# Transformer block: state-space and top-64 indexed attention mixing, gated feed-forward, two norms

A Trainium2 kernel in Tile, and a series of changes to it. Each change is traced through the code, then its result is given.

Weights stream in halves: `load` starts a DMA into `raw`, `fetch` splits the half into a rounded part and a remainder, and `next_half` hands the halves out in order. In `ws_tile` and the value loop TensorE forms each product with `mm3`, three matmuls on these parts, into two rotating `acc` banks, and ScalarE or VectorE evacuates each result. `ws_tile` and the value loop call `pump()` after every step, which resumes the generators in `background` (state-space scan, indexer, GLU input) so that their instructions are emitted between the projections. Tile derives the waits from the tile accesses. A tile that shares a tag gets its slot at its first write, once an earlier tile in that slot has met its last access; `issue_after` adds ordering on one engine.

## The inputs

The reference program's inputs, by name, type and shape:

~~~text
x: float32 [1, 256, 2048]
w_in: float32 [1, 2048, 3664]
ssm_a_re: float32 [1, 64, 64]
ssm_a_im: float32 [1, 64, 64]
ssm_log_dt: float32 [1, 64]
ssm_b_re: float32 [1, 64, 64, 16]
ssm_b_im: float32 [1, 64, 64, 16]
ssm_c_re: float32 [1, 64, 16, 64]
ssm_c_im: float32 [1, 64, 16, 64]
ssm_d: float32 [1, 64, 16]
w_glu: float32 [1, 1024, 1024]
b_glu: float32 [1, 1024]
w_out: float32 [1, 2048, 2048]
ln1_g: float32 [1, 2048]
ln1_b: float32 [1, 2048]
w_up: float32 [1, 2048, 5632]
w_gate: float32 [1, 2048, 5632]
conv_w: float32 [1, 3, 5632]
conv_b: float32 [1, 5632]
w_down: float32 [1, 5632, 2048]
ln2_g: float32 [1, 2048]
ln2_b: float32 [1, 2048]
~~~

## The kernel

This version passes the check below. Parts that the changes do not touch are left out, as marked.

~~~python
import math
from contextlib import ExitStack
import numpy as np
import concourse.bass as bass
import concourse.tile as tile
from concourse import mybir
from concourse._compat import with_exitstack
F32 = mybir.dt.float32
F32R = mybir.dt.float32r
I32 = mybir.dt.int32
AF = mybir.ActivationFunctionType
ALU = mybir.AluOpType
AX = mybir.AxisListType
PSUM = bass.MemoryType.PSUM
P = 128
S = 256
D = 2048
NF = 44
ALPHA = 2.0 ** 0.25
EPS = 1e-5
NEG = -1e30
OUT = -3e38
MAGIC = 1.5 * 2.0 ** 23
N_KEEP = 64
SCALE = 128.0 ** -0.5
WARM = 16
SSM_FROM = 6
LEAD = 5
LAG = 5
PACE = 4
BY_DMA = range(0)
PRM = {}
# ... lines 33 to 37 left out
NPRM = _o
CST = {}
# ... lines 40 to 44 left out
NCST = _o
CST_FIRST = CST["twice"][0]
def _constants():
    c = np.zeros((P, NCST), np.float32)
    def put(name, a):
        o, w = CST[name]
        c[:, o:o + w] = a
# ... lines 52 to 67 left out
def block_kernel(ctx: ExitStack, tc: tile.TileContext, x_t, x_n, prm_d, cst_d, ssm_d, w_u_d, w_in_d, w_kw_d, w_v_d,
                 w_glu_d, w_out_d, w_up_d, w_gate4_d, w_gate_d, w_down_d, ln_d, out_d):
    nc = tc.nc
    V, A, G, T = nc.vector, nc.scalar, nc.gpsimd, nc.tensor
    def pool(name, bufs=1, **kw):
        return tc.tile_pool(name=name, bufs=bufs, **kw)
# ... lines 74 to 97 left out
    def load():
        src = halves[state["next"]]
        raw = wraw.tile([P, 1024], F32, name="raw")
        nc.sync.dma_start(out=raw[:, :src.shape[1]], in_=src)
        n = state["next"]
        raws.append((raw, src.shape[1], special.get(n), src if n in BY_DMA else None))
        state["next"] += 1
    def fetch():
        with tc.high_priority():
# ... lines 107 to 109 left out
            h = own[0]() if own else wh.tile([P, 1024], F32R, name="wh")
            A.activation(h[:, :w], raw[:, :w], AF.Copy)
            l = own[1]() if own else wl.tile([P, 1024], F32R, name="wl")
# ... lines 113 to 117 left out
        ready.append((h, l))
    def next_half():
        while len(ready) < state["ahead"] and state["next"] < len(halves):
            fetch()
        return ready.pop(0)
    background = []
    def add_bg(gen, every):
        background.append([gen, every, 0])
    def pump():
        for job in list(background):
            job[2] += 1
            if job[2] >= job[1]:
                job[2] = 0
                if next(job[0], "end") == "end":
                    background.remove(job)
    def drain(gen=None):
        for job in list(background):
            if gen is None or job[0] is gen:
                for _ in job[0]:
                    pass
                background.remove(job)
    tables = []
    def in_turn(*args, **kw):
        if tables:
            with tc.issue_after(tables[-1]):
                ins = A.activation(*args, **kw)
        else:
            ins = A.activation(*args, **kw)
        tables.append(ins.ins)
    def split(h, l, src):
        A.activation(h, src, AF.Copy)
        V.tensor_sub(l, src, h.bitcast(F32))
    def mm3(out, lh, rh, start, stop):
        T.matmul(out, lhsT=lh[0], rhs=rh[0], start=start, stop=False)
        T.matmul(out, lhsT=lh[1], rhs=rh[0], start=False, stop=False)
        return T.matmul(out, lhsT=lh[0], rhs=rh[1], start=False, stop=stop).ins
    def act_tiles(what):
        return [ahl.tile([P, 4, 2, S], F32R, name=f"{what}{j}", tag=f"hl{j}") for j in range(4)]
    def both_parts(tiles):
        return [(t[:, :, 0, :], t[:, :, 1, :]) for t in tiles]
    def wide_half(out, half, tiles, kh):
        def passes(low):
            for k in range(8):
                r = tiles[(kh * 8 + k) // 4][:, k % 4]
                yield low, half[low][:, k * P:(k + 1) * P], r[:, 0] if low else r
        steps = list(passes(1)) + list(passes(0)) if kh else list(passes(0)) + list(passes(1))
        for i, (low, w, r) in enumerate(steps):
            ins = T.matmul(out[:, 0] if low else out, lhsT=w, rhs=r, start=kh == 0 and i == 0, stop=kh == 1 and i == 15)
        return ins.ins
    def add_parts(t, hi, lo):
        A.activation(t, lo, AF.Copy)
        V.tensor_tensor(t, t, hi, op=ALU.add)
    def kt_of(tiles, kt):
        h, l = tiles[kt // 4]
        return h[:, kt % 4, :], l[:, kt % 4, :]
    prm = const.tile([P, NPRM], F32, name="prm")
    cst = const.tile([P, NCST], F32, name="cst")
# ... lines 175 to 181 left out
    raw_b = st.tile([P, 2, 512], F32, name="raw_b", tag="t3")
    raw_c = proj.tile([P, 2, 512], F32, name="raw_c", tag="kv")
    xraw = [proj.tile([P, 1024], F32, name=f"xraw{j}", tag=("qi0", "qi1", "q0", "q1")[j]) for j in range(4)]
    def load_x(j, c=slice(0, 1024)):
        with tc.high_priority():
            nc.sync.dma_start(out=xraw[j][:, c], in_=x_t[:, j * 1024 + c.start:j * 1024 + c.stop])
            h, l = (t[:, c.start // S:c.stop // S] for t in xt[j])
            split(h, l, xraw[j][:, c].rearrange("p (a b) -> p a b", b=S))
    def load_some(t, src, lo, hi):
        nc.sync.dma_start(out=t[:, lo:hi], in_=src[:, lo:hi])
# ... lines 192 to 194 left out
    def by_pieces(n):
        with tc.high_priority():
            raw, h, l = wraw.tile([P, 1024], F32, name="raw"), wh.tile([P, 1024], F32R, name="wh"), wl.tile([P, 1024], F32R, name="wl")
        ready.append((h, l))
        for c in pieces:
            yield
            with tc.high_priority():
                load_some(raw, halves[n], c.start, c.stop)
                split(h[:, c], l[:, c], raw[:, c])
# ... lines 204 to 208 left out
    for c in pieces:
        load_x(0, c)
        next(first_halves[0], None)
    for g in first_halves[1:]:
        for _ in pieces:
            next(g, None)
    load_some(prm, prm_d, PRM["d"][0], NPRM)
    for c in pieces:
# ... lines 217 to 223 left out
    def pc(name, i=None):
        o, w = PRM[name]
        return prm[:, o:o + w] if i is None else prm[:, o + i:o + i + 1]
    def cc(name, i=None):
        o, w = CST[name]
        return cst[:, o:o + w] if i is None else cst[:, o + i:o + i + 1]
    ident = cc("ident")
    ps = pre.enter_context(pool("ps", space=PSUM))
    def acc_tile():
        return ps.tile([P, 512], F32, name="acc", bufs=2)
    def misc_tile():
        return ps.tile([P, 512], F32, name="misc", bufs=2)
    pb = ExitStack()
    psb = pb.enter_context(pool("psb", space=PSUM))
    warm = st.tile([P, 1024], mybir.dt.bfloat16, name="warm", tag="ustk")[:, :512]
    V.memset(warm, 1.0)
    wp = misc_tile()
    for _ in range(WARM):
        T.matmul(wp, lhsT=warm[:, :P], rhs=warm, start=True, stop=True)
    last_mm = []
    def ws_tile(evac, m=P):
        acc = acc_tile()[:m, :S]
        for kt in range(16):
            if kt % 8 == 0:
                half = next_half()
            c = (kt % 8) * m
            last_mm[:] = [mm3(acc, (half[0][:, c:c + m], half[1][:, c:c + m]), kt_of(xt, kt), kt == 0, kt == 15)]
            pump()
        with tc.high_priority():
            return evac(acc)
    evacs = []
    def proj_tile(name, t=None):
        if t is None:
            t = proj.tile([P, S], F32, name=name)
        evacs.append(ws_tile(lambda acc: A.activation(t, acc[:, :S], AF.Copy)).ins)
        return t
    def proj_four(name, where=proj):
        t = where.tile([P, 4, S], F32, name=name)
        return [proj_tile(name, t[:, i]) for i in range(4)]
    ut, yt, hs = [], [], {}
    def u_tile(ct, acc):
        t = proj.tile([P, 2, P], F32, name=f"u{ct}")
        A.activation(t.rearrange("p two k -> p k two"), acc.rearrange("p (k two) -> p k two", two=2), AF.Copy)
        ut.append(t)
    bu = psb.tile([P, 2, 2, 512], F32, name="bu")
    accs = [a[:, :S] for a in [acc_tile(), acc_tile()] + [bu[:, i, j] for i in range(2) for j in range(2)]]
    for n in range(12):
        q, pair = divmod(n, 3)
        half = next_half()
        if n == 5:
            load_some(cst, cst_d, 0, CST_FIRST)
# ... lines 275 to 278 left out
        for t in range(2):
            for k in range(4):
                c = slice((4 * t + k) * P, (4 * t + k + 1) * P)
                mm3(accs[2 * pair + t], (half[0][:, c], half[1][:, c]), kt_of(xt, 4 * q + k), q == 0 and k == 0, q == 3 and k == 3)
        if q == 3:
            with tc.high_priority():
                for t in range(2):
                    u_tile(2 * pair + t, accs[2 * pair + t])
    first_loads.close()
    sc = ExitStack()
    ssmc = sc.enter_context(pool("ssmc"))
    bt = ssmc.tile([P, 8, 2, 2, P], F32, name="bt")
    cbd = [ssmc.tile([P, 32, 32], F32, name=f"cbd{i}") for i in range(4)]
    dfull = ssmc.tile([P, 8, 4, 32], F32, name="dfull")
    f2 = ssmc.tile([P, 32], F32, name="f2")
    r2 = ssmc.tile([P, 32], F32, name="r2")
    tab = [ssmc.tile([P, 2, 512], F32, name=n) for n in ("cos0", "sin0")]
    def by_pair(out, a, bi, row):
        for s_ in range(2):
            for ch in range(4):
                i = bi * 8 + ch * 2 + s_
                ins = A.activation(out[:, s_, ch * 128:(ch + 1) * 128], row, AF.Copy, scale=a[:, i:i + 1])
        return ins.ins
    def angles(bi, c, s):
        by_pair(c, f2, bi, cc("iota"))
        V.tensor_scalar(s, c, MAGIC, MAGIC, op0=ALU.add, op1=ALU.subtract)
        V.tensor_tensor(c, c, s, op=ALU.subtract)
        in_turn(s, c, AF.Sin, scale=2.0 * math.pi)
        A.activation(c, c, AF.Abs)
        in_turn(c, c, AF.Sin, scale=-2.0 * math.pi, bias=cc("halfpi"))
        return tables[-1]
    small = [at.tile([P, w // 32, 32], F32, name=f"small{i}", tag=t, bufs=n)
             for t, w, n in (("rel", 512, 2), ("score", S, 2), ("kbdl", 512, 1)) for i in range(n)]
    small = [t[:, i] for t in small for i in range(t.shape[1])]
    def t32(dt=F32):
        t = small.pop(0)
        return t if dt == F32 else t.bitcast(dt)
    def tt(a, b, op, o=None):
        o = t32() if o is None else o
        V.tensor_tensor(o, a, b, op=op)
        return o
    def ts(a, s1, op0, s2=None, op1=None, o=None):
        o = t32() if o is None else o
        if op1 is None:
            V.tensor_scalar(o, a, s1, None, op0=op0)
        else:
            V.tensor_scalar(o, a, s1, s2, op0=op0, op1=op1)
        return o
    def stt(a, s, b, op0, op1, o=None):
        o = t32() if o is None else o
        V.scalar_tensor_tensor(o, a, s, b, op0=op0, op1=op1)
        return o
    def round_of(a, k):
        y = ts(a, k, ALU.mult)
        return ts(y, MAGIC, ALU.add, MAGIC, ALU.subtract, y)
# ... lines 334 to 383 left out
    def bc(a):
        return a.unsqueeze(2).broadcast_to([P, 32, 16])
    work = {}
    for what, u_, v_ in (("b", st.tile([P, 2, 32, 16], F32, name="uvB", tag="t5"), st.tile([P, 2, 32, 16], F32, name="oB", tag="t1a")),
                         ("c", proj.tile([P, 2, 32, 16], F32, name="uvC", tag="q0"), proj.tile([P, 2, 32, 16], F32, name="oC", tag="q1"))):
        work[what] = u_, [v_[:, 0], v_[:, 1]]
    def cmul(what, ra, xa, rb, xb, op, o=None):
        uv, free = work[what]
        V.tensor_tensor(uv[:, 0], xa, bc(ra), op=ALU.mult)
        V.tensor_tensor(uv[:, 1], xb, bc(rb), op=ALU.mult)
        if o is None:
            o = free.pop(0)
        V.tensor_tensor(o, uv[:, 0], uv[:, 1], op=op)
        return o
# ... lines 398 to 400 left out
    def blockdiag(dst, src):
        for g in range(2):
            ins = A.activation(dst[:, :, g * 16:g * 16 + 16], src, AF.Copy, scale=cc("mg", g))
        return ins.ins
    bbd = [st.tile([P, 32, 2, 32], F32, name=f"bbd{i}", tag=("cs", "t12b")[i]) for i in range(2)]
    bA = cmul("b", fr, b_re, fi, b_im, ALU.subtract)
    blockdiag(bbd[0][:, :, 0, :], bA)
    bB = cmul("b", frs, b_im, fis, b_re, ALU.add)
    blockdiag(bbd[1][:, :, 0, :], bB)
    bC = cmul("b", ar, bA, ai, bB, ALU.subtract, b_re)
    blockdiag(bbd[0][:, :, 1, :], bC)
    bD = cmul("b", ar, bB, ai, bA, ALU.add, b_im)
    last_b = blockdiag(bbd[1][:, :, 1, :], bD)
    with tc.issue_after(last_b):
        last_angle = angles(0, *tab)
    for ct in range(8):
        tp = misc_tile()
        for h in range(2):
            for ri in range(2):
                k = (h * 2 + ri) * P
                pr = ct * 4 + h * 2
                T.transpose(tp[:, k:k + P], bbd[ri][:, pr:pr + 2].rearrange("p a b c -> p (a b c)"), ident)
        A.activation(bt[:, ct].rearrange("p a b c -> p (a b c)"), tp, AF.Copy)
    def direct():
        with tc.issue_after(last_wl[0]):
            V.tensor_tensor(cn, c_im, bc(nsg), op=ALU.mult)
            own = [(cbd[0], c_re), (cbd[1], cn), (cbd[2], cmul("c", ar, c_re, ai, cn, ALU.add)),
                   (cbd[3], cmul("c", ar, cn, ai, c_re, ALU.subtract))]
        for dst, src in own:
            with tc.issue_after(last_angle):
                blockdiag(dst, src)
            yield
        dp = misc_tile()
        for ct in range(8):
            for q in range(4):
                o = dp[32 * q:32 * q + 32, ct * 32:ct * 32 + 32]
                pr = ct * 4 + q
                T.matmul(o, lhsT=bbd[0][:, pr, 0, :], rhs=cbd[0][:, pr, :], start=True, stop=False)
                T.matmul(o, lhsT=bbd[1][:, pr, 0, :], rhs=cbd[1][:, pr, :], start=False, stop=True)
            yield
        dm = proj.tile([P, 8, 32], F32, name="dm", tag="kw")
        V.tensor_tensor(dm, cc("m32").unsqueeze(1).broadcast_to([P, 8, 32]),
                        pc("d").unsqueeze(2).broadcast_to([P, 8, 32]), op=ALU.mult)
        V.tensor_tensor(dm, dm, dp[:, :256].rearrange("p (a b) -> p a b", b=32), op=ALU.add)
        for q in range(4):
            A.activation(dfull[:, :, q, :], dm, AF.Copy, scale=cc("mq", q))
    def ssm_in(bi):
        ustk = st.tile([P, 2, 2, P], F32, name="ustk")
        for c in range(2):
            for h in range(2):
                for sd in range(2):
                    q = 2 * h + sd
                    for e in range(2):
                        r = 64 * sd + 32 * e
                        nc.sync.dma_start(out=ustk[r:r + 32, c, h, :], in_=ut[2 * bi + c][32 * q:32 * q + 32, 1 - e, :])
        def t4(name):
            return st.tile([P, 2, 512], F32, name=name)
        if bi == 0:
            c, s = tab
        else:
            cs = st.tile([P, 2, 2, 512], F32, name="cs")
            c, s = cs[:, 0], cs[:, 1]
            angles(bi, c, s)
        dec = t4("dec")
        with tc.issue_after(last_angle):
            by_pair(dec, r2, bi, cc("after0"))
        yield
        bu = psb.tile([P, 2, 2, 512], F32, name="bu")
# ... lines 469 to 481 left out
        else:
            t12 = st.tile([P, 2, 2, 512], F32, name="t12b")
# ... lines 484 to 501 left out
    def ssm_out(bi):
        hv = hs[bi]
        yp = misc_tile().rearrange("p (c e k) -> p c e k", c=2, e=2)
        for c_ in range(2):
            ct = 2 * bi + c_
            dd = st.tile([P, P], F32, name="dd")
            with tc.issue_after(last_angle):
                A.activation(dd, ident, AF.Copy, scale=pc("d", ct))
            for e in (1, 0):
                lead = dd if e else dfull[:, ct].rearrange("p a b -> p (a b)")
                T.matmul(yp[:, c_, e, :], lhsT=lead, rhs=ut[ct][:, e, :], start=True, stop=False)
                yield
                k1 = 1 - e
                for ri in range(2):
                    for q in range(4):
                        k = (c_ * 2 + q // 2) * 128
                        T.matmul(yp[32 * q:32 * q + 32, c_, e, k1:], lhsT=cbd[k1 * 2 + ri][:, ct * 4 + q, :],
                                 rhs=hv[ri][:, q % 2, k:k + 128 - k1], start=False, stop=ri == 1)
                    yield
        for c_ in range(2):
            y = proj.tile([P, S], F32, name=f"y{2 * bi + c_}", tag=f"u{2 * bi + c_}")
            A.activation(y.rearrange("p (k e) -> p e k", e=2), yp[:, c_], AF.Copy)
            yt.append(y)
        yield
    def ssm():
        yield from ssm_in(0)
        yield from direct()
        for bi in range(4):
            for _ in range(PACE):
                yield
            if bi < 3:
                yield from ssm_in(bi + 1)
            for _ in range(PACE):
                yield
            yield from ssm_out(bi)
    ssm_job = ssm()
    for ct in range(6, 8):
        if ct == SSM_FROM:
            add_bg(ssm_job, 1)
        ws_tile(lambda acc: u_tile(ct, acc))
    def index_four(name, low_tag):
        parts = [proj.tile([P, 4, S], F32R, name=name + n, tag=tag) for n, tag in (("h", name), ("l", low_tag))]
        tiles = [(parts[0][:, i], parts[1][:, i]) for i in range(4)]
        for h, l in tiles:
            ws_tile(lambda acc: split(h, l, acc[:, :S]))
        return tiles
    qit = index_four("qi0", "qi0l") + index_four("qi1", "q1")
    kw = proj.tile([P, S], F32, name="kw")[0:80]
    ws_tile(lambda acc: A.activation(kw, acc, AF.Copy), m=80)
    kbd = []
    wi = [proj.tile([P, 16], F32, name=f"wi{b}") for b in range(2)]
    nm = []
    def indexer():
        for e in range(2):
            own = cc("mg")[:, e:e + 1]
            A.activation(kbd[0][:, e], kps[:, :S], AF.Copy, scale=own)
            V.scalar_tensor_tensor(kbd[1][:, e], kps[:, :S], own, kbd[0][:, e].bitcast(F32), op0=ALU.mult, op1=ALU.subtract)
        for b in range(2):
            A.activation(wi[b], kps[:, S + b * 128 + 64:S + b * 128 + 80], AF.Copy, scale=1.0 / 32.0)
        yield
        banks = psb.tile([P, 2, 2, 512], F32, name="ibanks", tag="bu")
        for b in range(2):
            w = 128 * (b + 1)
            score = at.tile([P, S], F32, name="score", bufs=2)
            for g in range(4):
                rel = []
                for hp in (2 * g, 2 * g + 1):
                    bank = banks[:, hp // 2 % 2, hp % 2]
                    out = bank[:, :2 * w].rearrange("p (e s) -> p e s", e=2)
                    (qh, ql), (kh, kl) = (t[:, b * 128:(b + 1) * 128] for t in qit[hp]), (t[:, :, 0:w] for t in kbd)
                    for i, (q, k) in enumerate(((qh, kh), (ql, kh), (qh, kl))):
                        with tc.issue_after(last_mm[0]):
                            T.matmul(out, lhsT=q, rhs=k, start=i == 0, stop=i == 2)
                        if i:
                            yield
                    t = at.tile([P, 512], F32, name="rel", bufs=2)
                    A.activation(t[:, :2 * w], bank[:, :2 * w], AF.Relu)
                    rel.append(t)
                for hp in (2 * g, 2 * g + 1):
                    for e in range(2):
                        hd = 2 * hp + e
                        V.scalar_tensor_tensor(score[:, :w], rel[hp % 2][:, e * w:(e + 1) * w],
                                               wi[b][:, hd:hd + 1], cc("cm")[:, S - w:] if hd == 0 else score[:, :w],
                                               op0=ALU.mult, op1=ALU.add)
            m8 = at.tile([P, 8], F32, name="m8", bufs=2)
            for r in range(N_KEEP // 8):
                V.max(m8, score[:, :w])
                V.match_replace(score[:, :w], m8, score[:, :w], OUT)
            V.tensor_scalar(score[:, :w], score[:, :w], OUT * 0.5, NEG, op0=ALU.is_gt, op1=ALU.mult)
            V.tensor_tensor(score[:, :w], score[:, :w], cc("nd")[:, S - w:], op=ALU.add)
            nm.append(score)
    kv = proj.tile([P, 4, S], F32, name="kv")
    kt_ = [proj_tile("k0", kv[:, 0])]
    kp = acc_tile()
    T.matmul(kp[:, :S], lhsT=cc("twice")[0:64, :], rhs=kw[0:64, :], start=True, stop=True)
    for b in range(2):
        T.transpose(kp[:, S + b * 128:S + b * 128 + 80], kw[:, b * 128:(b + 1) * 128], ident[0:80, 0:80])
    kps = at.tile([P, 512], F32, name="kps", tag="rel", bufs=2)
    with tc.high_priority():
        A.activation(kps[:, :S], kp[:, :S], AF.Copy)
        for b in range(2):
            bs = slice(S + b * 128, S + b * 128 + 80)
            A.activation(kps[:, bs], kp[:, bs], AF.Copy)
    while 3 not in hs:
        next(ssm_job)
    kbd.append(st.tile([P, 2, S], F32R, name="kbdh", tag="ustk"))
    kbd.append(at.tile([P, 2, S], F32R, name="kbdl"))
    index_job = indexer()
    add_bg(index_job, 4)
    kt_ += [proj_tile("k1", kv[:, 1])]
    vt = [kv[:, 2 + b] for b in range(2)]
    accs = [acc_tile() for _ in range(2)]
    for n in range(4):
        half = next_half()
        for kt, b in [(kt, b) for kt in range(4) for b in range(2)] if 0 < n < 3 else [(kt, b) for b in range(2) for kt in range(4)]:
            c = kt * S
            xh, xl = kt_of(xt, 4 * n + kt)
            tk = slice(b * 128, (b + 1) * 128)
            last_mm[:] = [mm3(accs[b][:, :S], (xh[:, tk], xl[:, tk]), (half[0][:, c:c + S], half[1][:, c:c + S]),
                              4 * n + kt == 0, 4 * n + kt == 15)]
            pump()
            if 4 * n + kt == 15:
                with tc.high_priority():
                    A.activation(vt[b], accs[b][:, :S], AF.Copy)
    qt = proj_four("q0")
    drain(ssm_job)
    sc.close()
    post = pre.enter_context(pool("post"))
    class Attend:
        def __init__(self, c, b):
            self.c, self.b, self.w = c, b, 128 * (b + 1)
        def scores(self):
            c, b, w = self.c, self.b, self.w
            self.e4 = e4 = post.tile([P, 4, w], F32, name=f"e4{b}", bufs=2)
            self.mx = mx = post.tile([P, 4], F32, name="mx", bufs=4)
            nh = 512 // w
            for g0 in range(0, 4, nh):
                lp = misc_tile()
                for g in range(g0, g0 + nh):
                    T.matmul(lp[:, (g - g0) * w:(g - g0 + 1) * w], lhsT=qt[4 * c + g][:, b * 128:(b + 1) * 128],
                             rhs=kt_[c][:, 0:w], start=True, stop=True)
                for g in range(g0, g0 + nh):
                    hd = c * 4 + g
                    V.scalar_tensor_tensor(e4[:, g], lp[:, (g - g0) * w:(g - g0 + 1) * w], SCALE * 2.0 ** (hd + 1),
                                           nm[b][:, :w], op0=ALU.mult, op1=ALU.add)
            V.tensor_reduce(mx, e4, axis=AX.X, op=ALU.max)
            V.tensor_tensor(mx, mx, cc("nslope")[:, c * 4:c * 4 + 4], op=ALU.mult)
        def weights(self):
            e4 = self.e4
            sm = post.tile([P, 4], F32, name="sm", bufs=2)
            for g in range(4):
                in_turn(e4[:, g], e4[:, g], AF.Exp, scale=2.0 ** -(self.c * 4 + g + 1), bias=self.mx[:, g:g + 1],
                        accum_out=sm[:, g:g + 1])
            rs = post.tile([P, 4], F32, name="rs", bufs=2)
            V.reciprocal(rs, sm)
            for g in range(4):
                V.tensor_scalar(e4[:, g], e4[:, g], rs[:, g:g + 1], None, op0=ALU.mult)
        def turn(self):
            self.pt = []
            for sb in range(self.b + 1):
                tp = misc_tile()
                for g in range(4):
                    T.transpose(tp[:, g * 128:(g + 1) * 128], self.e4[:, g, sb * 128:(sb + 1) * 128], ident)
                t = post.tile([P, 512], F32, name="pt", bufs=3)
                A.activation(t, tp, AF.Copy)
                self.pt.append(t)
        def values(self):
            c, b = self.c, self.b
            op = misc_tile()
            for sb in range(b + 1):
                T.matmul(op, lhsT=vt[sb][:, c * 128:(c + 1) * 128], rhs=self.pt[sb], start=sb == 0, stop=sb == b)
            tk = slice(b * 128, (b + 1) * 128)
            h, l = mix[2 + c]
            split(h[:, :, tk], l[:, :, tk], op.rearrange("p (a b) -> p a b", a=4))
    a00, a10, a01, a11 = (Attend(c, b) for b in range(2) for c in range(2))
    yh4 = [st.tile([P, 4, S], F32R, name=f"yh{i}", tag=("t1a", "t2a")[i]) for i in range(2)]
    yl4 = [st.tile([P, 4, S], F32R, name=f"yl{i}", tag=("t3", "t5")[i]) for i in range(2)]
    yh, yl = ([t[i // 4][:, i % 4] for i in range(8)] for t in (yh4, yl4))
    mix = [None, None, (post.tile([P, 4, S], F32R, name="mixh"), post.tile([P, 4, S], F32R, name="mixl")), None]
    def glu_in():
        for i in range(8):
            with tc.issue_after(evacs[-1]):
                in_turn(yt[i], yt[i], AF.Gelu)
            split(yh[i], yl[i], yt[i])
            yield
    add_bg(glu_in(), 1)
    qt += proj_four("q1", post)
    drain()
    pb.close()
    pso = pre.enter_context(pool("pso", space=PSUM))
    hl_tiles = act_tiles("mix")
    hl = both_parts(hl_tiles)
    mix = [hl[0], hl[1], mix[2], hl[3]]
    def glu_products(acc, half, kts):
        for kt in kts:
            mm3(acc[:, :S], (half[0][:, kt * P:(kt + 1) * P], half[1][:, kt * P:(kt + 1) * P]), (yh[kt], yl[kt]),
                kt == 0, kt == 7)
    def glu_acc(nt):
        return pso.tile([P, 512], F32, name="glu", tag=("o00", "o01", "o10", "o11")[nt % 4])
    first_glu = [(glu_acc(nt), next_half()) for nt in range(2)]
    for some in (range(6), range(6, 8)):
        for acc, half in first_glu:
            glu_products(acc, half, some)
    for nt in range(8):
        h, l = mix[nt // 4]
        if nt < 2:
            acc = first_glu[nt][0]
        else:
            acc = glu_acc(nt)
            glu_products(acc, next_half(), range(8))
        sgm = post.tile([P, S], F32, name="sgm", bufs=2)
        in_turn(sgm, acc[:, :S], AF.Sigmoid, bias=pc("bglu", nt))
        V.tensor_tensor(sgm, sgm, yt[nt], op=ALU.mult)
        split(h[:, nt % 4, :], l[:, nt % 4, :], sgm)
        if nt == 3:
            a00.scores()
        if nt == 4:
            a10.scores()
    tmp.close()
    zp = ctx.enter_context(pool("zp", side="right"))
    z = zp.tile([P, 2, D], F32, name="z")
    nc.sync.dma_start(out=z, in_=x_n)
    def root_ready(pl):
        t = pl.tile([P, 1], F32, name="root")
        in_turn(t, cc("eps"), AF.Sqrt)
    def mean_of(pl, stats_b):
        mv = pl.tile([P, 2], F32, name="mv", bufs=2)
        V.bn_aggr(mv, stats_b)
        ve = pl.tile([P, 1], F32, name="ve", bufs=2)
        V.tensor_scalar(ve, mv[:, 1:2], EPS, None, op0=ALU.add)
        return mv[:, 0:1], ve
    def root_of(pl, ve):
        sq = pl.tile([P, 1], F32, name="sq", bufs=2)
        in_turn(sq, ve, AF.Sqrt)
        return sq
    def rstd_steps(pl, ve, sq):
        y = pl.tile([P, 1], F32, name="yr", bufs=2)
        V.reciprocal(y, sq)
        yield y
        q = pl.tile([P, 1], F32, name="qr", bufs=2)
        V.scalar_tensor_tensor(q, y, ve, y, op0=ALU.mult, op1=ALU.mult)
        yield y
        V.tensor_scalar(q, q, -0.5, 1.5, op0=ALU.mult, op1=ALU.add)
        yield y
        V.tensor_tensor(y, y, q, op=ALU.mult)
        yield y
    def rstd_of(pl, ve, sq):
        return list(rstd_steps(pl, ve, sq))[-1]
    more = ExitStack()
    wxh = more.enter_context(pool("wxh", 5))
    wxl = more.enter_context(pool("wxl", 4))
    stats = post.tile([P, 2, 4, 6], F32, name="stats")
    def residual(b, db, acc):
        zs = z[:, b, db * 512:(db + 1) * 512]
        V.scalar_tensor_tensor(zs, zs, ALPHA, acc, op0=ALU.mult, op1=ALU.add)
        V.bn_stats(stats[:, b, db, :], zs)
    class Norm1:
        def __init__(self, b):
            self.b, self.tp = b, {}
        def cols(self, j):
            return z[:, self.b, j * 512:(j + 1) * 512]
        def factors(self):
            self.mean, self.ve = mean_of(post, stats[:, self.b])
        def centre(self):
            zs = self.cols(0)
            V.scalar_tensor_tensor(zs, zs, self.mean, ln10[:, 0], op0=ALU.subtract, op1=ALU.mult)
        def root(self):
            self.sq = root_of(post, self.ve)
        def scale(self, js):
            for j in js:
                zs = self.cols(j)
                if j == 0:
                    self.rstd = rstd_of(post, self.ve, self.sq)
                    V.scalar_tensor_tensor(zs, zs, self.rstd, ln10[:, 1], op0=ALU.mult, op1=ALU.add)
                else:
                    V.tensor_scalar(zs, zs, self.mean, self.rstd, op0=ALU.subtract, op1=ALU.mult)
        def turn(self, j):
            self.tp[j] = misc_tile()
            for k in range(4):
                T.transpose(self.tp[j][:, k * 128:(k + 1) * 128], self.cols(j)[:, k * 128:(k + 1) * 128], ident)
        def parts(self, j):
            src = self.tp.pop(j).rearrange("p (a b) -> p a b", a=4)
            if j:
                t = post.tile([P, 4, 128], F32, name="h1f", tag="pt", bufs=3)
                for k in range(4):
                    A.activation(t[:, k], src[:, k], AF.Identity, scale=pc("g1", 4 * j + k), bias=pc("b1", 4 * j + k))
                src = t
            tk = slice(self.b * 128, (self.b + 1) * 128)
            h, l = hl[j]
            split(h[:, :, tk], l[:, :, tk], src)
    def spare(i):
        if i % 11 == 4:
            return lambda: wxh.tile([P, 1024], F32R, name="wxh"), lambda: proj.tile([P, 1024], F32R, name="wxl4", tag="qi0l")
        if i % 11 < 4:
            return lambda: wxh.tile([P, 1024], F32R, name="wxh"), lambda: wxl.tile([P, 1024], F32R, name="wxl")
        n = i % 11 - 5
        return (lambda: proj.tile([P, 1024], F32R, name="wqh", tag=("qi0", "q0")[n]),
                lambda: proj.tile([P, 1024], F32R, name="wql", tag=("qi1", "q1")[n]))
    first = halves_before_spare
    for i in range(22):
        if i % 11 < 7:
            special[first + i] = spare(i)
    def rows_half(out, tiles, kt0, half, b, n):
        tk = slice(b * 128, (b + 1) * 128)
        for k in range(2):
            kt = kt0 + k
            h, l = kt_of(tiles, kt)
            w = slice(k * 512, (k + 1) * 512)
            mm3(out, (h[:, tk], l[:, tk]), (half[0][:, w], half[1][:, w]), kt == 0, kt == n - 1)
            pump()
    def row_banks(i):
        return [pso.tile([P, 512], F32, name=f"o{i}{b}") for b in range(2)]
    oacc = [row_banks(0), row_banks(1), [acc_tile() for _ in range(2)], None]
    a00.weights()
    a10.weights()
# ... lines 817 to 819 left out
    with tc.manual_schedule(engines={mybir.EngineType.PE}):
        for some in (range(4), range(4, 6), range(6, 8)):
            if 6 in some:
                root_ready(post)
                ln10 = proj.tile([P, 2, 512], F32, name="ln10", tag="kv")
                for i in range(2):
                    nc.sync.dma_start(out=ln10[:, i], in_=ln_d[i:i + 1, :512].broadcast_to([P, 512]))
                state["ahead"] = 10
            for db in range(3):
                for i in some:
                    half = next_half()
                    for b in range(2):
                        beside.get(unit, lambda: None)()
                        rows_half(oacc[db][b], mix, 2 * i, half, b, 16)
                        unit += 1
                if 7 in some:
                    for b in range(2):
                        residual(b, db, oacc[db][b])
    oacc[3], gacc = row_banks(1), row_banks(0)
    kept = {}
    def step(s, b):
        if b == 0:
            kept[s] = next_half()
        half = kept[s] if b == 0 else kept.pop(s)
        if s < 8:
            rows_half(oacc[3][b], mix, 2 * s, half, b, 16)
        else:
            rows_half(gacc[b], hl, 2 * (s - 8), half, b, 16)
# ... lines 848 to 901 left out
    gate4 = [at.tile([P, 512], F32, name="gate4", tag="rel", bufs=2) for _ in range(2)]
# ... lines 903 to 911 left out
    act = ff.tile([P, NF, S], F32, name="act")
    ln_t = {}
    def load_ln(which):
        for i, n in enumerate(("g", "b")):
            ln_t[n] = lnp.tile([P, D], F32, name=f"ln{n}")
            nc.sync.dma_start(out=ln_t[n], in_=ln_d[which * 2 + i:which * 2 + i + 1, :].broadcast_to([P, D]))
    with pool("pd", space=PSUM) as pd:
        for f in range(NF):
            pu = []
            for which in range(1 if f < 4 else 2):
                p = pd.tile([P, 2, S], F32, name=f"pd{which}", bufs=2)
                for kh in range(2):
                    last = wide_half(p, next_half(), h1t, kh)
                t = ff.tile([P, S], F32, name=f"sum{which}", bufs=2)
                add_parts(t, p[:, 0], p[:, 1])
                pu.append(t)
            if f < 4:
                if f % 2 == 0:
                    gt = pe0.tile([P, 2, S], F32, name="gt", tag=f"e0{f // 2}")
# ... lines 931 to 934 left out
            hc = ff.tile([P, S], F32, name="hc", bufs=2)
# ... lines 936 to 952 left out
    accs = [[pool_.tile([P, 512], F32, name=f"e{b}{db}") for db in range(4)] for b, pool_ in enumerate((pe0, pe1))]
    def spare2(i):
        if i < 2:
            room = []
            def high():
                room.append(ahl.tile([P, 2, 1024], F32R, name="wx", tag=f"hl{i + 2}"))
                return room[0][:, 0]
            return high, lambda: room.pop()[:, 1]
        return lambda: wx2.tile([P, 1024], F32R, name=f"wxh{i}"), lambda: wx2.tile([P, 1024], F32R, name=f"wxl{i}")
# ... lines 962 to 965 left out
    def act_split(f):
        if f < 1:
            h, l = (ff.tile([P, S], F32R, name=f"act{n}{f}") for n in "hl")
        else:
            slot, place = (f - 1) // 4, (f - 1) % 4
            if place == 0:
                parts[slot] = ahl.tile([P, 4, 2, S], F32R, name="acthl", tag=f"hl{slot % 2}")
            h, l = (parts[slot][:, place, i] for i in range(2))
        split(h, l, act[:, f, :])
        return h, l
    def down(f, b, db, hl, half):
        tk = slice(b * 128, (b + 1) * 128)
        w = slice((db % 2) * 512, (db % 2) * 512 + 512)
        mm3(accs[b][db], (hl[0][:, tk], hl[1][:, tk]), (half[0][:, w], half[1][:, w]), f == 0,
            f == (NF - 1 if (b, db) != (1, 3) else NF - LAG - 1))
    stats = ff.tile([P, 2, 8, 6], F32, name="stats2")
    root_ready(ff)
    def residual2(b, db, whole=True):
        zs = z[:, b, db * 512:(db + 1) * 512]
        V.scalar_tensor_tensor(zs, zs, ALPHA, accs[b][db], op0=ALU.mult, op1=ALU.add)
        for i in range(2 if whole else 0):
            V.bn_stats(stats[:, b, 2 * db + i, :], zs[:, i * 256:i * 256 + 256])
# ... lines 988 to 991 left out
        def cols(db):
            cs = slice(db * 512, (db + 1) * 512)
            return cs, z[:, b, cs]
# ... lines 995 to 1007 left out
    def ln2_last(b):
# ... lines 1009 to 1014 left out
        def first(c0, w):
            cs = slice(c0, c0 + w)
            V.scalar_tensor_tensor(z[:, b, cs], z[:, b, cs], mean, ln_t["g"][:, cs], op0=ALU.subtract, op1=ALU.mult)
        def store(cs):
            nc.sync.dma_start(out=out_d[b * 128:(b + 1) * 128, cs], in_=z[:, b, cs])
# ... lines 1020 to 1022 left out
        diag = ff.tile([P, P], F32, name="diag")
# ... lines 1024 to 1076 left out
    def ktiles(w):
        k, n = w.shape
        return c(w.reshape(k // P, P, n).transpose(1, 0, 2).reshape(P, -1))
    def pairs(a):
        return a.reshape(32, 2, 64, -1).transpose(1, 2, 0, 3).reshape(P, -1)
    prm = np.zeros((P, NPRM), np.float32)
    def put(name, a):
        o, w = PRM[name]
        prm[:, o:o + w] = a
# ... lines 1086 to 1106 left out
    def ftiles(w):
        return c(w.reshape(16, P, NF, P).transpose(2, 1, 0, 3).reshape(NF, P, 2048))
# ... lines 1109 to 1115 left out
def kernel(**inputs):
# ... lines 1117 to 1120 left out
    for name, a in _layout(inputs).items():
        arrays[f"in_{name}_dram"] = a
        args.append(nc.dram_tensor(f"in_{name}_dram", a.shape, mybir.dt.from_np(a.dtype), kind="ExternalInput").ap())
    args.append(nc.dram_tensor("out_0_dram", (S, D), F32, kind="ExternalOutput").ap())
# ... lines 1125 to 1129 left out
~~~

## The check

Each version is built for the chip and then run in the instruction-level simulator with its race detector on. The run must end, and the outputs must be finite and agree with the reference within bounds. A version can fail by a data race (a PSUM bank conflict among them), a semaphore race, a deadlock, NaN or inf, wrong values, a read of memory that it has not written, or a refusal by the build. The simulator fills memory that was never written with NaN and refuses most reads of bytes that still belong to an earlier tile. Tile gives a tile its slot at its first write; tiles of one tag take their slots in the order in which the code first writes them, while other ready work may be reordered; a deadlock over slots is found when the kernel is built.

## Change 1, to the kernel above

~~~diff
--- before.py
+++ after.py
@@ -257,8 +257,8 @@
             t = proj.tile([P, S], F32, name=name)
         evacs.append(ws_tile(lambda acc: A.activation(t, acc[:, :S], AF.Copy)).ins)
         return t
-    def proj_four(name, where=proj):
-        t = where.tile([P, 4, S], F32, name=name)
+    def proj_four(name):
+        t = proj.tile([P, 4, S], F32, name=name)
         return [proj_tile(name, t[:, i]) for i in range(4)]
     ut, yt, hs = [], [], {}
     def u_tile(ct, acc):
@@ -607,7 +607,7 @@
     kbd.append(st.tile([P, 2, S], F32R, name="kbdh", tag="ustk"))
     kbd.append(at.tile([P, 2, S], F32R, name="kbdl"))
     index_job = indexer()
-    add_bg(index_job, 4)
+    add_bg(index_job, 5)
     kt_ += [proj_tile("k1", kv[:, 1])]
     vt = [kv[:, 2 + b] for b in range(2)]
     accs = [acc_tile() for _ in range(2)]
@@ -685,7 +685,7 @@
             split(yh[i], yl[i], yt[i])
             yield
     add_bg(glu_in(), 1)
-    qt += proj_four("q1", post)
+    qt += proj_four("q1")
     drain()
     pb.close()
     pso = pre.enter_context(pool("pso", space=PSUM))
@@ -749,7 +749,7 @@
         return list(rstd_steps(pl, ve, sq))[-1]
     more = ExitStack()
     wxh = more.enter_context(pool("wxh", 5))
-    wxl = more.enter_context(pool("wxl", 4))
+    wxl = more.enter_context(pool("wxl", 5))
     stats = post.tile([P, 2, 4, 6], F32, name="stats")
     def residual(b, db, acc):
         zs = z[:, b, db * 512:(db + 1) * 512]
~~~

The change moves the `q1` projection tile from `post` into `proj`, steps `index_job` on every fifth `pump()` instead of every fourth, and gives `wxl` a fifth buffer. Two things are to be checked: whether every `indexer` read of the `qi1` low part under tag `q1` is emitted before `q1` is first written, and whether `a11.scores` reads `q1` before `spare`'s `wql` takes that slot.

`index_four("qi1", "q1")` puts the low parts of `qit[4]` to `qit[7]` into one tile under tag `q1` of `proj`, and `indexer` reads them as `ql`. Resumption 1 ends at the bare `yield`; each `hp` then takes two, so the last `ql` matmul, `b` = 1 and `hp` = 7, comes in resumption 32. From `add_bg(index_job, 5)` on, `k1`, the value loop and `q0` pump 16 + 32 + 64 times, and the first `q1` projection 16 times. These 128 pumps give 25 resumptions before the evacuation that first writes `q1`.

Resumption 32 falls on pump 160, the last step of the third `q1` projection, and `tc.issue_after(last_mm[0])` puts its matmuls behind that step's `mm3`. That `mm3` needs an `acc` slot. Both are held by the first two projections, whose evacuations write `q1`, and `q1` waits for the old tile's last `ql` read. The circle is closed.

`wql` can be written only after `special` is filled, further down; the second place comes later than this circle.

Verdict: it deadlocks.

Result: the version deadlocked.

~~~text
DeadlockException: Deadlock detected!
Tile ln10_3723 (needed by I-3724, InstDMACopy from kernel.py::826) is waiting for a slot of tag 'kv' of pool 'proj' (bufs=1); all of that tag's slots are held by kv_1972.
Tile q1_2590 (needed by I-2682, InstActivation from kernel.py::258) is waiting for a slot of tag 'q1' (without tag= or offset=, a tile's tag is its name) of pool 'proj' (bufs=1); all of that tag's slots are held by qi1l_1449.
Tile acc_2758 (needed by I-2765, InstMatmult from kernel.py::151) is waiting for a slot of tag 'acc' (without tag= or offset=, a tile's tag is its name) of pool 'ps' (bufs=2); all of that tag's slots are held by acc_2591, acc_2683.
[cut]
~~~

## Change 2, to the kernel above

~~~diff
--- before.py
+++ after.py
@@ -694,21 +694,13 @@
     mix = [hl[0], hl[1], mix[2], hl[3]]
     def glu_products(acc, half, kts):
         for kt in kts:
-            mm3(acc[:, :S], (half[0][:, kt * P:(kt + 1) * P], half[1][:, kt * P:(kt + 1) * P]), (yh[kt], yl[kt]),
-                kt == 0, kt == 7)
-    def glu_acc(nt):
-        return pso.tile([P, 512], F32, name="glu", tag=("o00", "o01", "o10", "o11")[nt % 4])
-    first_glu = [(glu_acc(nt), next_half()) for nt in range(2)]
-    for some in (range(6), range(6, 8)):
-        for acc, half in first_glu:
-            glu_products(acc, half, some)
+            last_mm[:] = [mm3(acc[:, :S], (half[0][:, kt * P:(kt + 1) * P], half[1][:, kt * P:(kt + 1) * P]), (yh[kt], yl[kt]),
+                              kt == 0, kt == 7)]
+            pump()
     for nt in range(8):
         h, l = mix[nt // 4]
-        if nt < 2:
-            acc = first_glu[nt][0]
-        else:
-            acc = glu_acc(nt)
-            glu_products(acc, next_half(), range(8))
+        acc = acc_tile()
+        glu_products(acc, next_half(), range(8))
         sgm = post.tile([P, S], F32, name="sgm", bufs=2)
         in_turn(sgm, acc[:, :S], AF.Sigmoid, bias=pc("bglu", nt))
         V.tensor_tensor(sgm, sgm, yt[nt], op=ALU.mult)
~~~

The change accumulates all eight GLU tiles one after another in `acc_tile()` buffers instead of `pso` banks, without the split first pair, and adds `last_mm` and `pump()` to `glu_products`. Two things are to be checked: whether each `acc` slot's `Sigmoid` read precedes its reuse, through to `oacc[2]`, and whether `next_half()` still hands each `nt` its own weights while `pump()` adds no other work.

`acc_tile` gives tag `acc` two buffers. Each pass of `for nt in range(8):` takes one, lets `glu_products` write 24 matmuls, and emits `in_turn(sgm, acc[:, :S], AF.Sigmoid, bias=pc("bglu", nt))`, the tile's only reader, before the next pass begins. The tile of `nt` + 2 therefore claims a slot whose reader is already emitted. That reader needs its own bank, an `sgm` slot and the table activation before it, all of them earlier code; `sgm` is consumed in its own pass. The two tiles of `oacc[2]` are first written after all eight Sigmoids, so no slot waits on later work.

`ready.pop(0)` hands halves out in the order in which `fetch` appended them. The old code asked for `nt` 0 and 1, then 2 to 7; the new loop asks for 0 to 7, the same eight calls in the same sequence. The `drain()` before the loop has run every job to its end and removed it, and no `add_bg` follows before the loop, so `pump()` walks an empty list. `last_mm` is read in `indexer`, which has ended.

Verdict: it passes the check.

Result: the version passed the check.

## Change 3, to the kernel above

~~~diff
--- before.py
+++ after.py
@@ -257,8 +257,8 @@
             t = proj.tile([P, S], F32, name=name)
         evacs.append(ws_tile(lambda acc: A.activation(t, acc[:, :S], AF.Copy)).ins)
         return t
-    def proj_four(name, where=proj):
-        t = where.tile([P, 4, S], F32, name=name)
+    def proj_four(name):
+        t = proj.tile([P, 4, S], F32, name=name)
         return [proj_tile(name, t[:, i]) for i in range(4)]
     ut, yt, hs = [], [], {}
     def u_tile(ct, acc):
@@ -607,7 +607,7 @@
     kbd.append(st.tile([P, 2, S], F32R, name="kbdh", tag="ustk"))
     kbd.append(at.tile([P, 2, S], F32R, name="kbdl"))
     index_job = indexer()
-    add_bg(index_job, 4)
+    add_bg(index_job, 5)
     kt_ += [proj_tile("k1", kv[:, 1])]
     vt = [kv[:, 2 + b] for b in range(2)]
     accs = [acc_tile() for _ in range(2)]
@@ -685,7 +685,7 @@
             split(yh[i], yl[i], yt[i])
             yield
     add_bg(glu_in(), 1)
-    qt += proj_four("q1", post)
+    qt += proj_four("q1")
     drain()
     pb.close()
     pso = pre.enter_context(pool("pso", space=PSUM))
@@ -749,7 +749,7 @@
         return list(rstd_steps(pl, ve, sq))[-1]
     more = ExitStack()
     wxh = more.enter_context(pool("wxh", 5))
-    wxl = more.enter_context(pool("wxl", 4))
+    wxl = more.enter_context(pool("wxl", 5))
     stats = post.tile([P, 2, 4, 6], F32, name="stats")
     def residual(b, db, acc):
         zs = z[:, b, db * 512:(db + 1) * 512]
@@ -790,9 +790,7 @@
             h, l = hl[j]
             split(h[:, :, tk], l[:, :, tk], src)
     def spare(i):
-        if i % 11 == 4:
-            return lambda: wxh.tile([P, 1024], F32R, name="wxh"), lambda: proj.tile([P, 1024], F32R, name="wxl4", tag="qi0l")
-        if i % 11 < 4:
+        if i % 11 < 5:
             return lambda: wxh.tile([P, 1024], F32R, name="wxh"), lambda: wxl.tile([P, 1024], F32R, name="wxl")
         n = i % 11 - 5
         return (lambda: proj.tile([P, 1024], F32R, name="wqh", tag=("qi0", "q0")[n]),
~~~

The change allocates `q1` in `proj`, steps `index_job` every fifth `pump()`, and replaces the `wxl4` tile under tag `qi0l` with a fifth `wxl` buffer. Two things are to be checked: whether the five-buffer `wxl` fits in SBUF and serves every `spare` half, and whether all `indexer` matmuls reading `qi1`'s low part under tag `q1` are emitted before the first `q1` evacuation writes that slot.

`q1` is `[P, 4, S]` in F32, 4 KiB per partition, and leaves `post`; the fifth `wxl` buffer of 1024 F32R values adds 4 KiB. Tag `q1` of `proj` already has that size from `xraw`, so the sum is unchanged. `i % 11 < 5` names five halves in each round, against five `wxh` and five `wxl` buffers. The first place holds.

After `add_bg(index_job, 5)`, `k1`, the values, `q0` and the first `q1` projection pump 16 + 32 + 64 + 16 = 128 times, which is 25 resumptions. `indexer` spends one before its loops and two per `hp`, so the `ql` reads of `hp` 4 to 7 at `b` = 1 remain; the last is in resumption 32, pump 160.

Pump 160 ends the third `q1` projection, and `tc.issue_after(last_mm[0])` holds that read behind its last `mm3`. The third projection needs one of two `acc` slots; the first two projections keep both until their evacuations write `q1`. `q1` needs the slot that the pending reads keep. Nothing in this ring can move.

Verdict: it deadlocks.

Result: the version deadlocked.

~~~text
DeadlockException: Deadlock detected!
Tile ln10_3723 (needed by I-3724, InstDMACopy from kernel.py::824) is waiting for a slot of tag 'kv' of pool 'proj' (bufs=1); all of that tag's slots are held by kv_1972.
Tile q1_2590 (needed by I-2682, InstActivation from kernel.py::258) is waiting for a slot of tag 'q1' (without tag= or offset=, a tile's tag is its name) of pool 'proj' (bufs=1); all of that tag's slots are held by qi1l_1449.
Tile acc_2758 (needed by I-2765, InstMatmult from kernel.py::151) is waiting for a slot of tag 'acc' (without tag= or offset=, a tile's tag is its name) of pool 'ps' (bufs=2); all of that tag's slots are held by acc_2591, acc_2683.
[cut]
~~~

## Change 4, to the kernel above

~~~diff
--- before.py
+++ after.py
@@ -576,13 +576,10 @@
                             yield
                     t = at.tile([P, 512], F32, name="rel", bufs=2)
                     A.activation(t[:, :2 * w], bank[:, :2 * w], AF.Relu)
-                    rel.append(t)
-                for hp in (2 * g, 2 * g + 1):
                     for e in range(2):
                         hd = 2 * hp + e
-                        V.scalar_tensor_tensor(score[:, :w], rel[hp % 2][:, e * w:(e + 1) * w],
-                                               wi[b][:, hd:hd + 1], cc("cm")[:, S - w:] if hd == 0 else score[:, :w],
-                                               op0=ALU.mult, op1=ALU.add)
+                        V.scalar_tensor_tensor(score[:, :w], t[:, e * w:(e + 1) * w], wi[b][:, hd:hd + 1],
+                                               cc("cm")[:, S - w:] if hd == 0 else score[:, :w], op0=ALU.mult, op1=ALU.add)
             m8 = at.tile([P, 8], F32, name="m8", bufs=2)
             for r in range(N_KEEP // 8):
                 V.max(m8, score[:, :w])
~~~

The change issues the two `score` updates of each `hp` right after its `Relu`, instead of after both `hp` of a group. Two things are to be checked: whether `score` still accumulates heads in `hd` order starting from `cc("cm")`, and whether each `rel` slot's reads are emitted before a later `t` is first written there.

`hp` runs through 0 to 7, and the inner loop sets `hd = 2 * hp + e`, so the updates are emitted for `hd` 0 to 15 in both forms. Only `hd == 0` takes `cc("cm")`; the other fifteen read `score[:, :w]` and write it in place, so each depends on the one before it. `t` is the tile that `rel[hp % 2]` named, with the same `e * w` columns and the same `wi[b]` column. The sum and its order stay the same.

Tag `rel` has two buffers. `kps` occupies one at first, and its readers, the `kbd` and `wi` lines, stand before the first `yield`. Each `t` is written by one `Relu` and read by its two updates, now emitted before the next `hp` begins, so a `t` that reuses a slot comes after every read of the earlier tile. Those reads need `wi`, `score` and `cm`, nothing later. The 33 yields are untouched: `indexer` ends in resumption 34, pump 136 of the 176 before `drain()`.

Verdict: it passes the check.

Result: the version passed the check.

## Change 5, on top of change 2

~~~diff
--- before.py
+++ after.py
@@ -422,7 +422,7 @@
                 T.transpose(tp[:, k:k + P], bbd[ri][:, pr:pr + 2].rearrange("p a b c -> p (a b c)"), ident)
         A.activation(bt[:, ct].rearrange("p a b c -> p (a b c)"), tp, AF.Copy)
     def direct():
-        with tc.issue_after(last_wl[0]):
+        if 1:
             V.tensor_tensor(cn, c_im, bc(nsg), op=ALU.mult)
             own = [(cbd[0], c_re), (cbd[1], cn), (cbd[2], cmul("c", ar, c_re, ai, cn, ALU.add)),
                    (cbd[3], cmul("c", ar, cn, ai, c_re, ALU.subtract))]
@@ -607,7 +607,7 @@
     kbd.append(st.tile([P, 2, S], F32R, name="kbdh", tag="ustk"))
     kbd.append(at.tile([P, 2, S], F32R, name="kbdl"))
     index_job = indexer()
-    add_bg(index_job, 4)
+    add_bg(index_job, 5)
     kt_ += [proj_tile("k1", kv[:, 1])]
     vt = [kv[:, 2 + b] for b in range(2)]
     accs = [acc_tile() for _ in range(2)]
@@ -685,7 +685,7 @@
             split(yh[i], yl[i], yt[i])
             yield
     add_bg(glu_in(), 1)
-    qt += proj_four("q1", post)
+    qt += proj_four("q1")
     drain()
     pb.close()
     pso = pre.enter_context(pool("pso", space=PSUM))
@@ -741,7 +741,7 @@
         return list(rstd_steps(pl, ve, sq))[-1]
     more = ExitStack()
     wxh = more.enter_context(pool("wxh", 5))
-    wxl = more.enter_context(pool("wxl", 4))
+    wxl = more.enter_context(pool("wxl", 5))
     stats = post.tile([P, 2, 4, 6], F32, name="stats")
     def residual(b, db, acc):
         zs = z[:, b, db * 512:(db + 1) * 512]
@@ -782,9 +782,7 @@
             h, l = hl[j]
             split(h[:, :, tk], l[:, :, tk], src)
     def spare(i):
-        if i % 11 == 4:
-            return lambda: wxh.tile([P, 1024], F32R, name="wxh"), lambda: proj.tile([P, 1024], F32R, name="wxl4", tag="qi0l")
-        if i % 11 < 4:
+        if i % 11 < 5:
             return lambda: wxh.tile([P, 1024], F32R, name="wxh"), lambda: wxl.tile([P, 1024], F32R, name="wxl")
         n = i % 11 - 5
         return (lambda: proj.tile([P, 1024], F32R, name="wqh", tag=("qi0", "q0")[n]),
~~~

The change drops `issue_after(last_wl[0])` in `direct`, steps `index_job` every fifth `pump()`, moves `q1` into `proj`, and uses a fifth `wxl` buffer instead of `wxl4`. Two things are to be checked: whether `direct`'s `cn` and `cmul` stay correctly ordered by data dependencies alone, and whether `indexer` has emitted every read of `qi1`'s low part, tag `q1`, before `q1` is first written.

In `direct`, VectorE writes `cn` from `c_im`, and both `cmul` calls read `cn` and share `uv`. Every one of these is a tile access, so Tile orders the write of `cn` before its readers and each use of `uv` before the next. `issue_after(last_wl[0])` only added an order on one engine; without it the values are the same. The first place holds.

`indexer` needs one resumption before its loops and two per `hp`; its last `ql` read, `b` = 1 and `hp` = 7, is in resumption 32. With a step of 5 that is pump 160. `k1`, the values and `q0` take 112 pumps and each `q1` projection 16, so the first write of `q1` is emitted after pump 128, with 25 resumptions done.

Pump 160 closes the third `q1` projection, and `tc.issue_after(last_mm[0])` keeps the read behind its last `mm3`. That projection lacks an `acc` slot: the first two hold both until their evacuations write `q1`. `q1` waits for the slot of `qi1`'s low part, which waits for that read.

Verdict: it deadlocks.

Result: the version deadlocked.

~~~text
DeadlockException: Deadlock detected!
Tile ln10_3723 (needed by I-3724, InstDMACopy from kernel.py::816) is waiting for a slot of tag 'kv' of pool 'proj' (bufs=1); all of that tag's slots are held by kv_1972.
Tile q1_2590 (needed by I-2682, InstActivation from kernel.py::258) is waiting for a slot of tag 'q1' (without tag= or offset=, a tile's tag is its name) of pool 'proj' (bufs=1); all of that tag's slots are held by qi1l_1449.
Tile acc_2758 (needed by I-2765, InstMatmult from kernel.py::151) is waiting for a slot of tag 'acc' (without tag= or offset=, a tile's tag is its name) of pool 'ps' (bufs=2); all of that tag's slots are held by acc_2591, acc_2683.
[cut]
~~~
